# A change to a kernel

A Trainium2 kernel in Tile. Each change is traced through the code before it is run; then its result is given, and at the end why.

## The inputs

From the reference program:

~~~python
D_MODEL = 1024
BATCH = 1
SEQ = 1024
DEPTH = 1
D_RG = D_MODEL
RG_BLOCK_W = 256
RG_BLOCKS = D_RG // RG_BLOCK_W
CONV_W = 4
RG_C = 8.0
HG_EXPAND = 128
HG_HEADS = D_MODEL // HG_EXPAND
HG_DK = HG_EXPAND
HG_DV = D_MODEL // HG_HEADS
HG_CHUNK = 32
F_MIN = 1e-30
D_FF = 4 * D_MODEL
NORM_EPS = 1e-6
SPLIT_SIZES = (D_RG, D_RG, HG_HEADS * HG_DK, HG_HEADS * HG_DK, HG_HEADS * HG_DV, HG_HEADS * HG_DV, D_MODEL, D_MODEL)
D_IN = sum(SPLIT_SIZES)
SPLIT_POINTS = tuple(np.cumsum(SPLIT_SIZES)[:-1].tolist())
kernel_name = 'hybrid_rglru_hgrn2_gated_trunk'
_drawn_inputs = setup_inputs
def setup_inputs(seed: int = 0) -> dict:
    key = jax.random.key(seed)
    ks = jax.random.split(key, 20)
    f32 = jnp.float32
    nrm = lambda k, shape, scale: jax.random.normal(k, shape, f32) * scale
    a_c = jax.random.uniform(ks[10], (DEPTH, D_RG), f32, minval=0.9, maxval=0.999)
    a0 = a_c ** (1.0 / RG_C)
    lam = jnp.log(a0) - jnp.log1p(-a0)
    return {
        'x': jax.random.normal(ks[0], (BATCH, SEQ, D_MODEL), f32),
        'lb_logits': nrm(ks[1], (DEPTH, HG_HEADS * HG_DK), 0.1),
        'norm_mix': 1.0 + nrm(ks[2], (DEPTH, D_MODEL), 0.02),
        'w_in': nrm(ks[3], (DEPTH, D_MODEL, D_IN), D_MODEL ** -0.5),
        'conv_w': nrm(ks[4], (DEPTH, CONV_W, D_RG), CONV_W ** -0.5),
        'conv_b': nrm(ks[5], (DEPTH, D_RG), 0.02),
        'w_r': nrm(ks[6], (DEPTH, RG_BLOCKS, RG_BLOCK_W, RG_BLOCK_W), RG_BLOCK_W ** -0.5),
        'b_r': nrm(ks[7], (DEPTH, D_RG), 0.02),
        'w_i': nrm(ks[8], (DEPTH, RG_BLOCKS, RG_BLOCK_W, RG_BLOCK_W), RG_BLOCK_W ** -0.5),
        'b_i': nrm(ks[9], (DEPTH, D_RG), 0.02),
        'lam': lam,
        'hg_norm': 1.0 + nrm(ks[11], (DEPTH, HG_DV), 0.02),
        'w_out': nrm(ks[12], (DEPTH, D_MODEL, D_MODEL), D_MODEL ** -0.5),
        'norm_mlp': 1.0 + nrm(ks[13], (DEPTH, D_MODEL), 0.02),
        'w_up': nrm(ks[14], (DEPTH, D_MODEL, D_FF), D_MODEL ** -0.5),
        'w_down': nrm(ks[15], (DEPTH, D_FF, D_MODEL), D_FF ** -0.5),
        'norm_final': 1.0 + nrm(ks[16], (D_MODEL,), 0.02),
    }
def setup_inputs(seed=0):
    import zlib
    import numpy as np
    out = dict(_drawn_inputs(seed))
    spreads = {}
    factors = {'norm_mix': 4.769,
     'b_r': 49.143,
     'b_i': 40.889,
     'hg_norm': 21.941,
     'norm_mlp': 13.672,
     'norm_final': 8.175,
     'conv_b': 4.785}
    for name, (base, spread) in spreads.items():
        noise = np.random.default_rng([zlib.crc32(name.encode()), seed]).standard_normal(out[name].shape)
        drawn = base * np.exp(spread * noise) if base else spread * noise
        out[name] = __import__('jax').numpy.asarray(drawn.astype(out[name].dtype))
    for name, factor in factors.items():
        out[name] = (out[name] * factor).astype(out[name].dtype)
    return out
~~~

## The kernel

This version passes the check below. Parts that the changes do not touch are left out, as marked.

~~~python
from contextlib import ExitStack
import numpy as np
import concourse.bass as bass
import concourse.tile as tile
from concourse import mybir
from concourse._compat import with_exitstack
from concourse.masks import make_identity
F32 = mybir.dt.float32
F32R = mybir.dt.float32r
U8 = mybir.dt.uint8
AF = mybir.ActivationFunctionType
ALU = mybir.AluOpType
PSUM = bass.MemoryType.PSUM
DRAM = bass.MemoryType.DRAM
P = 128
D = 1024
S = 1024
T = 512
NC = S // T
NPAIR = 4
EPS = 1e-6
F_MIN = 1e-30
GELU_C = 0.7978845608028654
GROUPS = {"xa": 0, "ga": 1, "q": 2, "f": 3, "v": 4, "g": 5, "ma": 6, "mb": 7}
ORDER = ("xa", "q", "f", "rg", "g", "mb", "ga", "ma")
N_PAIR_TILES = 15
MIX_TILES = NPAIR * N_PAIR_TILES
OUT_TILES = 8
V_TILES = 4
QUADS = 16
LEVELS = (2, 8)
PV_LB, PV_CB, PV_BR, PV_BI, PV_LAM, PV_CW, PV_HG = 0, 8, 16, 24, 32, 40, 72
PV_N = 73
@with_exitstack
def trunk(ctx: ExitStack, tc: tile.TileContext, x, xt1, wts, mlp, pv, gains, mask_f, mask_u, out):
    nc = tc.nc
    V, A, G, PE = nc.vector, nc.scalar, nc.gpsimd, nc.tensor
    const = ctx.enter_context(tc.tile_pool(name="const", bufs=1))
    wp = ctx.enter_context(tc.tile_pool(name="wp", bufs=1))
    ps = ctx.enter_context(tc.tile_pool(name="ps", bufs=1, space=PSUM))
    dram = ctx.enter_context(tc.tile_pool(name="dram", bufs=1, space=DRAM))
    def opened(name, **how):
        cm = tc.tile_pool(name=name, bufs=1, reuse_waits="tile", **how)
        return cm.__enter__(), lambda: cm.__exit__(None, None, None)
    a2y, close_y = opened("a2y")
    a2h, close_h = opened("a2h")
    def bank(tag, name):
        return ps.tile([P, 512], F32, tag=tag, name=name, bufs={"pj": 4, "sc": 2, "hg": 2}[tag])
    seq = []
    for c in range(NC):
        for p in range(NPAIR):
            if p % 2 == 0:
                at = MIX_TILES + OUT_TILES + p // 2 * V_TILES
                seq += list(range(at, at + V_TILES))
            seq += list(range(p * N_PAIR_TILES, (p + 1) * N_PAIR_TILES))
        seq += list(range(MIX_TILES, MIX_TILES + OUT_TILES))
    seq += [MIX_TILES + i for i in (4, 2, 3)]
    ready, made = {}, [0]
    in_order, pe_order = [True], [False]
    def keep(ins):
        if in_order[0]:
            tc.keep_in_program_order(ins)
        return ins
    def split(src, h, lo, engine=V):
        keep(A.copy(h, src))
        keep(engine.tensor_tensor(out=lo, in0=src, in1=h.bitcast(F32), op=ALU.subtract))
    def raw_tile(name):
        return wp.tile([P, 1024], F32, tag="raw", name=name, bufs=4)
    def load_w(i):
        raw = raw_tile(f"raw{i}")
        nc.sync.dma_start(raw, wts[i])
        return raw
    def split_w(i, raw, engine=V):
        h = wp.tile([P, 1024], F32R, tag="w", name=f"wH{i}", bufs=6)
        lo = wp.tile([P, 1024], F32R, tag="w", name=f"wL{i}", bufs=6)
        with tc.high_priority(400):
            split(raw, h, lo, engine)
        return h, lo
    raws = []
    def fill_w(n, engine=V):
        while made[0] < min(n, len(seq)):
            i = seq[made[0]]
            raw = raws.pop(0) if raws else load_w(i)
            ready[made[0]] = split_w(i, raw, engine)
            made[0] += 1
    def get_w(i, ahead=2):
        fill_w(i + ahead + 1)
        return ready.pop(i)
    used = [0]
    def next_w(more=True, ahead=2):
        used[0] += 1
        return get_w(used[0] - 1, ahead) if more else ready.pop(used[0] - 1)
    def mm3(o, ah, al, bh, bl, first, last, goes_on=False):
        how = {"skip_group_check": True} if goes_on else {}
        for a, b, begin, end in ((ah, bl, first, False), (ah, bh, False, False), (al, bh, False, last)):
            ins = PE.matmul(o, a, b, start=begin, stop=end, **how)
            if in_order[0] or pe_order[0]:
                tc.keep_in_program_order(ins)
    ones = const.tile([P, 2, P], F32, tag="ones", name="ones")
    V.memset(ones[:, 0, :], 1.0)
    A.activation(ones[:, 1, 0:1], ones[:, 0, 0:1], AF.Sqrt)
    gcol = ones[:, 1, 8 : 8 + D // P]
    ident = const.tile([P, P], F32, tag="ident", name="ident")
    make_identity(nc, ident)
    pvt = const.tile([P, PV_N], F32, tag="pvt", name="pvt")
    eps_t = const.tile([P, 1], F32, tag="eps", name="eps_t")
    G.memset(eps_t, EPS)
    mhalf = const.tile([P, 8], F32, tag="mhalf", name="mhalf")
    G.memset(mhalf, -0.5)
    def gain_tile(i):
        g = const.tile([P, D], F32, tag="gain", name=f"gain{i}", bufs=1)
        nc.scalar.dma_start(g, gains[i : i + 1, :].to_broadcast([P, D]))
        return g
    def norm_rows(xt, xn, gain, name):
        r = const.tile([P, 1], F32, tag="rstd", name=f"rstd_{name}", bufs=4)
        keep(A.activation(xn, xt, AF.Square, scale=D**-0.5, accum_out=r))
        keep(V.tensor_scalar(r, r, EPS, None, op0=ALU.add))
        keep(G.tensor_tensor(out=r, in0=r, in1=mhalf[:, 0:1], op=ALU.pow))
        keep(V.scalar_tensor_tensor(xn, xt, r[:, 0:1], gain, op0=ALU.mult, op1=ALU.mult))
    def transposed(xn, dst, tt, name):
        for h in range(2):
            pt = bank("hg", f"xT_{name}_{h}")
            for k in range(4):
                keep(PE.transpose(pt[:, k * P : (k + 1) * P], xn[:, (4 * h + k) * P : (4 * h + k + 1) * P], ident))
            cut = slice(tt * P, (tt + 1) * P)
            split(pt.rearrange("p (k t) -> p k t", k=4), dst[0][h][:, :, cut], dst[1][h][:, :, cut])
    def a2_set(pool, name):
        return [
            [pool.tile([P, 4, T], F32R, tag="a2", name=f"{name}{q}{h}", bufs=4) for h in range(2)] for q in ("H", "L")
        ]
    def kt(set_, k):
        return set_[0][k // 4][:, k % 4, :], set_[1][k // 4][:, k % 4, :]
    xt_cm = tc.tile_pool(name="xt", bufs=2)
    xt_pool = xt_cm.__enter__()
    def tile_x(name):
        return xt_pool.tile([P, D], F32, tag="xt", name=name)
    x2d = [dram.tile([P, D], F32, tag=f"x2_{t}", name=f"x2_{t}") for t in range(8)]
    gain0 = []
    mix = tc.tile_pool(name="mix", bufs=1)
    m = mix.__enter__()
    def mt(tag, name, shape=(P, T), dt=F32, bufs=1):
        return m.tile(list(shape), dt, tag=tag, name=name, bufs=bufs)
    mf = mt("mf", "mf", (P, 64))[:, 0:32]
    mu = mt("mu", "mu", (P, 7, 8, 32), U8)
    def small_inputs():
        nc.sync.dma_start(pvt, pv[:, 0:PV_N])
        nc.sync.dma_start(mf, mask_f)
        mu32 = mt("sn", "mu32", (P, 6, P)).rearrange("p a b -> p (a b)")[:, : 7 * 32]
        mu32 = mu32.rearrange("p (i b t) -> p i b t", i=7, b=1)
        nc.sync.dma_start(mu32, mask_u)
        return mu32
    par = const.tile([P, 8, 8], F32, tag="par", name="par")
    lbl = pvt[:, PV_LB : PV_LB + 8]
    lam = pvt[:, PV_LAM : PV_LAM + 8]
    lb, omlb, sp4 = par[:, 0, :], par[:, 1, :], par[:, 2, :]
    t3, t4, t5, t6 = (par[:, i, :] for i in range(3, 7))
    def parameters():
        tc.keep_in_program_order(V.tensor_tensor(out=t3, in0=lbl, in1=lbl, op=ALU.max))
        V.tensor_tensor(out=t3, in0=lbl, in1=t3, op=ALU.subtract)
        A.activation(t4, t3, AF.Sigmoid, scale=-1.0)
        A.activation(t3, t3, AF.Sigmoid)
        V.reciprocal(t4, t4)
        V.tensor_tensor(out=t3, in0=t3, in1=t4, op=ALU.mult)
        V.reciprocal(t4, t3)
        V.tensor_tensor(out=t3, in0=t3, in1=t4, op=ALU.mult)
        V.tensor_tensor(out=lb, in0=t3, in1=t3, op=ALU.subtract)
        V.tensor_scalar(lb, lb, 0.0, 1.0, op0=ALU.max, op1=ALU.min)
        V.tensor_scalar(omlb, lb, -1.0, 1.0, op0=ALU.mult, op1=ALU.add)
        V.tensor_scalar(t3, lam, -1.0, None, op0=ALU.mult)
        V.tensor_tensor(out=t4, in0=t3, in1=lam, op=ALU.min)
        A.activation(t4, t4, AF.Sigmoid)
        V.tensor_scalar(t5, t4, -1.0, 2.0, op0=ALU.mult, op1=ALU.add)
        V.reciprocal(t5, t5)
        V.tensor_tensor(out=t4, in0=t4, in1=t5, op=ALU.mult)
        V.tensor_tensor(out=t5, in0=t4, in1=t4, op=ALU.mult)
        V.tensor_scalar(t6, t5, 1.0 / 17, 1.0 / 15, op0=ALU.mult, op1=ALU.add)
        for n in (13, 11, 9, 7, 5, 3, 1):
            V.tensor_tensor(out=t6, in0=t6, in1=t5, op=ALU.mult)
            V.tensor_scalar(t6, t6, 1.0 / n, None, op0=ALU.add)
        V.tensor_tensor(out=t6, in0=t6, in1=t4, op=ALU.mult)
        V.tensor_scalar(t3, t3, 0.0, None, op0=ALU.max)
        V.scalar_tensor_tensor(t3, t6, 2.0, t3, op0=ALU.mult, op1=ALU.add)
        V.tensor_scalar(sp4, t3, 4.0, None, op0=ALU.mult)
    xcar = const.tile([P, 8, 3], F32, tag="xcar", name="xcar")
    G.memset(xcar, 0.0)
    hcar = const.tile([P, 8], F32, tag="hcar", name="hcar")
# ... lines 187 to 191 left out
    X_TAGS = ("g1", "g2", "on", "xc")
    turned_in, factors = [], []
    def second_rows():
        r = mt("hssq", "rs1", (P, 8), bufs=2)[:, 0:4]
        factors.append(r)
        for j, tag in enumerate(("xcH", "xcL", "f", "kk")):
            turned_in.append(mt(tag, f"xT1{j}", (P, 2, T)))
        for tt in range(4):
            rows = tile_x(f"x{4 + tt}")
            ins = nc.sync.dma_start(rows, x[(4 + tt) * P : (5 + tt) * P, :])
            if tt < 2:
                tc.keep_in_program_order(ins)
            if tt < 3:
                nc.sync.dma_start(turned_in[tt], xt1[tt])
            A.activation(rows, rows, AF.Square, scale=D**-0.5, accum_out=r[:, tt : tt + 1])
        nc.sync.dma_start(turned_in[3], xt1[3])
    def second_factors():
        diag = mt("rr", "rs1diag")
        r = factors[0]
        tc.keep_in_program_order(V.tensor_scalar(r, r, EPS, None, op0=ALU.add))
        G.tensor_tensor(out=r, in0=r, in1=mhalf[:, 0:4], op=ALU.pow)
        for tt in range(4):
            V.tensor_scalar(diag[:, tt * P : (tt + 1) * P], ident, r[:, tt : tt + 1], None, op0=ALU.mult)
        return diag
    def second_norm(diag):
        dst = a2_set(a2h, "hT1")
        everywhere = bank("hg", "rs1")
        for tt in range(4):
            cut = slice(tt * P, (tt + 1) * P)
            PE.matmul(everywhere[:, cut], ones[:, 0, :], diag[:, cut], start=True, stop=True)
        for j in range(4):
            for k in range(2):
                rows, u = turned_in[j][:, k, :], 2 * j + k
                V.scalar_tensor_tensor(rows, rows, gcol[:, u : u + 1], everywhere, op0=ALU.mult, op1=ALU.mult)
            part = slice(2 * (j % 2), 2 * (j % 2) + 2)
            split(turned_in[j], dst[0][j // 2][:, part, :], dst[1][j // 2][:, part, :])
        hT.append(dst)
    def opening():
        dst = a2_set(a2h, "hT0")
        hT.append(dst)
        nc.scalar.dma_start(gcol, pv[:, PV_N : PV_N + D // P])
        diag = mt("seg", "g0diag", (P, 1536))[:, 0:D]
        xts = [mt(X_TAGS[tt], f"x{tt}", (P, D)) for tt in range(4)]
        for what in ("x0", "w0", "x1", "w1", "w2", "x2", "x3"):
            i = int(what[1])
            if what[0] == "x":
                nc.sync.dma_start(xts[i], x[i * P : (i + 1) * P, :])
            else:
                raws.append(load_w(seq[i]))
        warm = bank("pj", "warm")
        def pace(n):
            for _ in range(n):
                keep(PE.matmul(warm[:, 0:P], ones[:, 0, :], ones[:, 0, :], start=True, stop=True))
        pace(7)
        g = const.tile([P, D], F32, tag="gain", name="gain0", bufs=1)
        gain0.append(g)
        pg = [bank("sc", f"gain_ps{h}") for h in range(2)]
        for h in range(2):
            cols = slice(h * 512, (h + 1) * 512)
            block = lambda a, b: (a.unsqueeze(b)).to_broadcast([P, 4, P])
            d4 = diag[:, cols].rearrange("p (c t) -> p c t", c=4)
            keep(V.tensor_tensor(out=d4, in0=block(ident, 1), in1=block(gcol[:, 4 * h : 4 * h + 4], 2), op=ALU.mult))
            keep(PE.matmul(pg[h], ones[:, 0, :], diag[:, cols], start=True, stop=True))
        halves = [slice(0, 512), slice(512, 1024)]
        xns, rs = {}, {}
        def inverse(tt):
            keep(V.reciprocal(rs[tt], rs[tt]))
        def stats(tt, whole=True):
            xns[tt] = mt("f" if tt % 2 == 0 else "tmp", f"xn0{tt}", (P, D))
            r = rs[tt] = const.tile([P, 1], F32, tag="rstd", name=f"rstd_x0{tt}", bufs=4)
            keep(A.activation(xns[tt], xts[tt], AF.Square, scale=D**-0.5, accum_out=r))
            keep(A.activation(r, r, AF.Sqrt, bias=eps_t))
            if whole:
                inverse(tt)
        def scaled(tt):
            for h in range(2):
                xn, xt = xns[tt][:, halves[h]], xts[tt][:, halves[h]]
                keep(V.scalar_tensor_tensor(xn, xt, rs[tt][:, 0:1], pg[h], op0=ALU.mult, op1=ALU.mult))
        pp = [bank("pj", f"pv_00_{tt}") for tt in range(4)]
        w = []
        def product(tt, j, part):
            for k in (2 * j, 2 * j + 1):
                hh, hl = (a[:, tt * P : (tt + 1) * P] for a in kt(dst, k))
                wh, wl = (a[:, k % 2 * 512 : (k % 2 + 1) * 512] for a in w[j])
                for n, (a, b) in enumerate(((hh, wh), (hl, wh)) if part == "h" else ((hh, wl),)):
                    keep(PE.matmul(pp[tt], a, b, start=(k, n, part) == (0, 0, "h"), stop=False))
        stats(0)
        scaled(0)
        fill_w(1, G)
        stats(1, False)
        transposed(xns[0], dst, 0, "x00")
        inverse(1)
        scaled(1)
        fill_w(2, G)
        fill_w(3)
        w.extend(next_w(False) for _ in range(3))
        for tt in range(4):
            for j, part in ((0, "h"), (0, "l"), (1, "h"), (2, "h")):
                product(tt, j, part)
            if tt < 3:
                transposed(xns[tt + 1], dst, tt + 1, f"x0{tt + 1}")
            if tt < 2:
                stats(tt + 2)
                scaled(tt + 2)
            for j in (1, 2):
                product(tt, j, "l")
        in_order[0] = False
        for h in range(2):
            A.copy(g[:, halves[h]], pg[h])
        return pp
    def project(c, name, at=(), do=None):
        pp = [bank("pj", f"pj_{name}_{s}") for s in range(2)]
        for half in range(2):
            wh, wl = next_w()
            for k in range(4):
                hh, hl = kt(hT[c], 4 * half + k)
                for s in range(2):
                    cols = slice(k * 256 + s * P, k * 256 + (s + 1) * P)
                    mm3(pp[s], wh[:, cols], wl[:, cols], hh, hl, half == 0 and k == 0, half == 1 and k == 3)
                    if 8 * half + 2 * k + s in at:
                        do()
        return pp
    def project_v(c, name, begun):
        v = mt("v", f"v_{name}", (P, 4, 512))
        pp = begun or [bank("pj", f"pv_{name}_{tt}") for tt in range(4)]
        def product(tt, j, w):
            cut = slice(tt * P, (tt + 1) * P)
            for k in (2 * j, 2 * j + 1):
                hh, hl = kt(hT[c], k)
                cols = slice(k % 2 * 512, (k % 2 + 1) * 512)
                mm3(pp[tt], hh[:, cut], hl[:, cut], w[0][:, cols], w[1][:, cols], k == 0, k == 7)
        for j in range(3 if begun else 0, V_TILES):
            w = next_w()
            for tt in range(4):
                product(tt, j, w)
        for tt in range(4):
            A.copy(v[:, tt, :], pp[tt])
        return v
    def conv(c, p, pp):
        xc = mt("xc", f"xc{c}{p}", (P, 2, T))
        for s in range(2):
            u = 2 * p + s
            xp = mt("xp", f"xp{c}{u}", (P, T + 64), bufs=2)
            V.tensor_copy(xp[:, 0:3], xcar[:, u, :])
            A.copy(xp[:, 3 : T + 3], pp[s])
            A.activation(
                xc[:, s, :],
                pp[s],
                AF.Identity,
                bias=pvt[:, PV_CB + u : PV_CB + u + 1],
                scale=pvt[:, PV_CW + 24 + u : PV_CW + 25 + u],
            )
            for j in range(3):
# ... lines 345 to 355 left out
        xl = mt("xcL", f"xcL{c}{p}", (P, 2, T), F32R)
        split(xc, xh, xl)
        return xc, xh, xl
    def rg_lru(c, p, xc, xh, xl):
        wh, wl = next_w()
        hs = mt("h", f"h{c}{p}", (P, 2, T))
        for s in range(2):
            u = 2 * p + s
            pr, pi = bank("pj", f"pr{c}{u}"), bank("pj", f"pi{c}{u}")
            for o, k0 in ((pr, 0), (pi, 2)):
                for k in range(2):
                    cols = slice((k0 + k) * 256 + s * P, (k0 + k) * 256 + (s + 1) * P)
                    mm3(o, wh[:, cols], wl[:, cols], xh[:, k, :], xl[:, k, :], k == 0, k == 1)
            w = mt("rw", f"rw{c}{u}")
            A.activation(w, pr, AF.Sigmoid, bias=pvt[:, PV_BR + u : PV_BR + u + 1])
            A.activation(w, w, AF.Tanh, scale=sp4[:, u : u + 1])
            ig = mt("ri", f"ri{c}{u}")
            A.activation(ig, pi, AF.Sigmoid, bias=pvt[:, PV_BI + u : PV_BI + u + 1])
            V.tensor_scalar(w, w, 0.0, None, op0=ALU.max)
            rec = mt("rr", f"rr{c}{u}")
            V.tensor_scalar(rec, w, 1.0, None, op0=ALU.add)
            V.reciprocal(rec, rec)
            A.activation(w, w, AF.Sqrt)
            V.tensor_tensor(out=ig, in0=ig, in1=xc[:, s, :], op=ALU.mult)
            V.scalar_tensor_tensor(w, w, 2.0, rec, op0=ALU.mult, op1=ALU.mult)
# ... lines 381 to 387 left out
    def q_of(c, p, pp):
        q1 = mt("q1", f"q1{c}{p}", (P, 1792))[:, 0:1536].rearrange("p (a b) -> p a b", b=3)
        sg = mt("tmp", f"sq{c}{p}", (P, 2, T))
        r2 = lambda a: a.rearrange("p (a b) -> p a b", b=2)
        for s in range(2):
            b = slice(256 * s, 256 * s + 256)
            A.activation(sg[:, s, :], pp[s], AF.Sigmoid)
            V.tensor_tensor(out=q1[:, b, 0:2], in0=r2(sg[:, s, :]), in1=r2(pp[s]), op=ALU.mult)
        return q1
    def f_of(c, p, pp):
        ff = mt("f", f"f{c}{p}", (P, 2 * T))
        kk = mt("kk", f"kk{c}{p}", (P, 2 * T))
        for s in range(2):
            u = 2 * p + s
            f, k = ff[:, s * T : (s + 1) * T], kk[:, s * T : (s + 1) * T]
            A.activation(f, pp[s], AF.Sigmoid)
            A.activation(k, pp[s], AF.Sigmoid, scale=-1.0)
            V.tensor_scalar(f, f, omlb[:, u : u + 1], lb[:, u : u + 1], op0=ALU.mult, op1=ALU.add)
            V.tensor_scalar(k, k, omlb[:, u : u + 1], None, op0=ALU.mult)
        V.tensor_scalar(ff, ff, F_MIN, 1.0, op0=ALU.max, op1=ALU.min)
        return ff, kk
    def hgrn(c, p, q1, f, kk, v):
        nm = f"{c}{p}"
        mul = lambda o, a, b: V.tensor_tensor(out=o, in0=a, in1=b, op=ALU.mult)
        mul(q1[:, :, 2], q1[:, :, 1], f[:, 1::2])
        dd = mt("dd", f"dd{nm}", (P, 8, 32))
        kb = mt("kb", f"kb{nm}", (P, 2 * T))
        turn = tc.keep_in_program_order
        def small(o, a, b):
            turn(PE.matmul(o, a, b, start=True, stop=True))
        def blocks(keys, rhs, name):
            pt = bank("sc", f"sc{name}_{nm}")[:, : 8 * 48].rearrange("p (n t) -> p n t", n=8)
            for n in range(8):
                for b in range(4):
                    k = 4 * n + b
                    small(pt[32 * b : 32 * b + 32, n, :], keys[:, 32 * k : 32 * k + 32], rhs(k))
            return pt
        def first_level(pt):
            pt = pt.rearrange("p n (a b) -> p n a b", b=3)
            d2 = dd.rearrange("p n (a b) -> p n a b", b=2)
            mf2 = mf.rearrange("p (a b) -> p a b", b=2).unsqueeze(1)
            mul(d2, pt[:, :, :, 0:2], mf2.to_broadcast([P, 8, 16, 2]))
            V.copy_predicated(dd[:, :, 1::2], mu[:, 0, :, 1::2], pt[:, :, :, 2])
        def level(li, cw, pt):
            pt = pt.rearrange("p n (a x) -> p (n a) x", x=6 * cw)
            dg = dd.rearrange("p n (a x) -> p (n a) x", x=4 * cw)
            for d, a in ((1, 0), (2, 3), (3, 5)):
                w = (4 - d) * cw
                m_ = mu[:, 3 * li + d, :, :].rearrange("p n (a x) -> p (n a) x", x=4 * cw)
                V.copy_predicated(dg[:, :, d * cw :], m_[:, :, d * cw :], pt[:, :, a * cw : a * cw + w])
        seg = mt("seg", f"seg{nm}", (P, 1536))
        f4 = f.rearrange("p (a b c) -> p a b c", b=4, c=2)
        qa = mt("qa", f"qa{nm}", (P, 1792)).rearrange("p (a b c) -> p a b c", b=7, c=2)
        mul(
            qa[:, :, 0:4, :],
            q1.rearrange("p (a b) c -> p a b c", b=4)[:, :, :, 0:3:2],
            f4[:, :, :, 0:1].to_broadcast([P, 128, 4, 2]),
        )
        mul(kb[:, 0::2], kk[:, 0::2], f[:, 1::2])
        A.copy(kb[:, 1::2], kk[:, 1::2])
        t4 = seg[:, 0:512]
        mul(t4, f[:, 0::2], f[:, 1::2])
        qb = mt("q1", f"qb{nm}", (P, 1792)).rearrange("p (a b) -> p a b", b=56)
        off = 512
        def take(n):
            nonlocal off
            off += n
            return seg[:, off - n : off]
# ... lines 456 to 521 left out
        before = t16[:, :, 0:1].unsqueeze(3).to_broadcast([P, 8, 2, 32])
        after = t16[:, :, 1:2].to_broadcast([P, 8, 32])
# ... lines 524 to 556 left out
        def step(s, n):
            kv = pkvs[s][:, n * P : (n + 1) * P]
            at = 4 * s + n
            if c == 0 and n == 0:
                V.tensor_copy(state(s, 1), kv)
            else:
                V.scalar_tensor_tensor(
                    state(s, n + 1), state(s, n), t128[:, at : at + 1], kv, op0=ALU.mult, op1=ALU.add
                )
# ... lines 566 to 597 left out
        rs = mt("hrs", f"hrs{nm}", (P, 8), bufs=2)
        G.tensor_tensor(out=rs, in0=ssq, in1=mhalf, op=ALU.pow)
        mul(on, on, rs.unsqueeze(2).to_broadcast([P, 8, P]))
        return on
    def gates(c, p, h, scores, dst):
        on = []
        def go_on():
            with tc.high_priority(300):
                try:
                    next(scores)
                except StopIteration as end:
                    on.append(end.value)
        next(scores)
        pg = project(c, f"g{c}{p}")
# ... lines 612 to 619 left out
        V.tensor_tensor(out=g2, in0=g2, in1=t, op=ALU.mult)
# ... lines 621 to 629 left out
        V.tensor_scalar(t, t, 0.044715, 1.0, op0=ALU.mult, op1=ALU.add)
        V.tensor_tensor(out=t, in0=t, in1=g1, op=ALU.mult)
        A.activation(t, t, AF.Tanh, scale=GELU_C)
        V.scalar_tensor_tensor(g1, t, 1.0, g1, op0=ALU.add, op1=ALU.mult)
# ... lines 634 to 644 left out
        V.scalar_tensor_tensor(g1, g1, 0.5, h, op0=ALU.mult, op1=ALU.mult)
        for s in range(2):
            V.tensor_tensor(out=t[:, s, :], in0=g1[:, s, :], in1=t[:, s, :], op=ALU.mult)
            V.tensor_tensor(out=t[:, s, :], in0=t[:, s, :], in1=g2[:, s, :], op=ALU.add)
            split(t[:, s, :], *kt(dst, 2 * p + s))
    def out_proj(c, ys, res, done, between=lambda: None):
        for hf in range(2):
            pp = [bank("pj", f"po{c}{hf}{tt}") for tt in range(4)]
# ... lines 653 to 668 left out
    def res0(tt, hf):
        return rows0[tt][:, hf * 512 : (hf + 1) * 512]
    def done0(tt, hf, xs):
        nc.sync.dma_start(x2d[tt][:, hf * 512 : (hf + 1) * 512], xs)
    xnd = [dram.tile([P, D], F32, tag=f"xn_{t}", name=f"xn_{t}") for t in range(4)]
    def early_norm(tt):
        xn = tile_x(f"xna_h{tt}")
        norm_rows(rows0[tt], xn, gain1, f"h{tt}")
        nc.sync.dma_start(xnd[tt], xn)
    sumd = [dram.tile([P, 2, 1024], F32, tag=f"sum{q}", name=f"sum{q}") for q in range(2)]
    def early_sums(q):
        ta, tb = tile_x(f"qa{q}"), tile_x(f"qb{q}")
        nc.sync.dma_start(ta, mlp[q, 0])
        nc.sync.dma_start(tb, mlp[q, 1])
        (a11, a21), (a12, a22) = ((t[:, 0:512], t[:, 512:1024]) for t in (ta, tb))
        V.tensor_tensor(out=a22, in0=a21, in1=a22, op=ALU.add)
        V.tensor_tensor(out=a21, in0=a21, in1=a11, op=ALU.add)
        V.tensor_tensor(out=a11, in0=a22, in1=a11, op=ALU.add)
        V.tensor_tensor(out=a12, in0=a11, in1=a12, op=ALU.add)
        for k, half in ((0, a22), (1, a11), (2, a21), (3, a12)):
            nc.sync.dma_start(sumd[q][:, k // 2, k % 2 * 512 : (k % 2 + 1) * 512], half)
# ... lines 690 to 722 left out
    PLAN = (
# ... lines 724 to 726 left out
    BANK = {"X": "pj", "Y": "sc", "Z": "hg"}
    def combos(b11, b21, b22, b12):
        V.tensor_tensor(out=b11, in0=b11, in1=b12, op=ALU.subtract)
        V.tensor_tensor(out=b12, in0=b22, in1=b12, op=ALU.subtract)
        V.scalar_tensor_tensor(b22, b11, -1.0, b22, op0=ALU.mult, op1=ALU.subtract)
        V.scalar_tensor_tensor(b21, b22, -1.0, b21, op0=ALU.mult, op1=ALU.subtract)
    pad, close_pad = opened("pad", side="right")
    pad.tile([P, 56], F32, tag="pad", name="pad")
    h2p = [opened(f"h2{i}", side="right") for i in range(4)]
    HOME = {"T4": 0, "B22": 0, "T3": 0, "B21": 1, "n2": 2, "t1": 2, "B11": 3}
    n2p, close_n2 = opened("n2")
    hop = {
        o: [h2p[HOME[o]][0].tile([P, 4, T], F32R, tag=o + q, name=f"h2{o}{q}") for q in ("H", "L")]
        for _, _, o in PLAN
        if o != "T4"
    }
    def rows_tile(tag, name):
        return n2p.tile([P, D], F32, tag=tag, name=name)
    x2s, xna, xns = {}, {}, {}
    for tt in (2, 0, 1):
        xna[tt] = rows_tile(f"a{tt}", f"xna{tt}")
    for tt in range(2):
        xns[tt] = rows_tile(f"n{tt}", f"xn_h{4 + tt}")
    for tt in range(2):
        x2s[tt] = rows_tile(f"s{tt}", f"x2s{tt}")
    xna[3] = rows_tile("a3", "xna3")
    for what in ("a0", "a1", "s0", "s1", "a2", "a3"):
        tt = int(what[1])
        if what[0] == "a":
            nc.sync.dma_start(xna[tt], xnd[tt])
        else:
            nc.sync.dma_start(x2s[tt], x[(4 + tt) * P : (5 + tt) * P, :])
    def cut(tt):
        return slice(tt * P, (tt + 1) * P)
    def op_split(src, o, tt, engine=V):
        split(src.rearrange("p (k t) -> p k t", k=4), hop[o][0][:, :, cut(tt)], hop[o][1][:, :, cut(tt)], engine)
    def turned(xn, tag, name, pin):
        for h in range(2):
            pt = bank(tag, f"xT_{name}_{h}")
            for k in range(4):
                t = PE.transpose(pt[:, k * P : (k + 1) * P], xn[:, (4 * h + k) * P : (4 * h + k + 1) * P], ident)
                if pin:
                    tc.keep_in_program_order(t)
            A.copy(xn[:, h * 512 : (h + 1) * 512], pt)
    def early_half(tt):
        turned(xna[tt], "hg", f"h{tt}", True)
        op_split(xna[tt][:, 0:512], "B11", tt)
        op_split(xna[tt][:, 512:1024], "B21", tt)
    sums_of = {}
    def stats(tt, hf):
        cols = slice(hf * 512, (hf + 1) * 512)
        first = tt not in sums_of
        if first:
            sums_of[tt] = const.tile([P, 2], F32, tag="ossq", name=f"ssq_h{4 + tt}", bufs=8)
        r = sums_of[tt]
        xn = xns[tt]
        mine = r[:, 0:1] if first else r[:, 1:2]
        A.activation(xn[:, cols], x2s[tt][:, cols], AF.Square, scale=D**-0.5, accum_out=mine)
        if not first:
            V.tensor_scalar(mine, mine, r[:, 0:1], EPS, op0=ALU.add, op1=ALU.add)
            G.tensor_tensor(out=mine, in0=mine, in1=mhalf[:, 0:1], op=ALU.pow)
            V.scalar_tensor_tensor(xn, x2s[tt], mine, gain1, op0=ALU.mult, op1=ALU.mult)
    def parts(tt):
        return [t[tt][:, h * 512 : (h + 1) * 512] for t in (xna, xns) for h in range(2)]
    def late_rows(tt, tag, pin):
        turned(xns[tt], tag, f"h{4 + tt}", pin)
# ... lines 793 to 813 left out
    for part in range(2):
# ... lines 815 to 822 left out
        done = {(tt, hf): 0 for tt in tts for hf in range(2)}
        def unit(hf, j, rows):
            for tt in rows:
                if (tt, hf) not in pp:
# ... lines 827 to 840 left out
        for i, (hf, j) in enumerate(units):
# ... lines 842 to 845 left out
            if part == 0 and i in (4, 5):
                k = i - 4
                w = h2p[HOME["T4"]][0].tile([P, 2, 1024], F32R, tag="T4" + "HL"[k], name=f"wE{k}")
# ... lines 849 to 871 left out
            if part == 1 and i == 5:
                hop["T4"] = [
                    h2p[HOME["T4"]][0].tile([P, 4, T], F32R, tag="T4" + q, name=f"h2T4{q}") for q in ("H", "L")
# ... lines 875 to 878 left out
    def load_quad(i, raws=raw_tile):
        raw_q[i] = [raws(f"q{i}{h}") for h in range(2)]
        for h in range(2):
            nc.sync.dma_start(raw_q[i][h], mlp[i, h])
    def quad_steps(i, pools, raws=raw_tile):
# ... lines 884 to 898 left out
        def single():
            many = 3 if pools[0] is w1p else 2
            t = pools[0].tile([P, 2, 512], F32R, tag="w1", name=f"wA11{i}", bufs=many)
            split(raw_q[i][0][:, 0:512], t[:, 0, :], t[:, 1, :])
            ops["A11"] = (t[:, 0, :], t[:, 1, :])
        def pair(src, names):
            def go():
                h, lo = (pools[1].tile([P, 1024], F32R, tag="w", name=f"w{names[0]}{i}{q}", bufs=6) for q in "HL")
                split(src(), h, lo)
                for j, o in enumerate(names):
                    cols = slice(j * 512, (j + 1) * 512)
                    ops[o] = (h[:, cols], lo[:, cols])
            return go
        def one(o, t):
            cols = slice(512, 1024) if o == "A22" else slice(0, 512)
            split(raw_q[i][0 if o == "A11" else 1][:, cols], t[:, 0, :], t[:, 1, :])
            ops[o] = (t[:, 0, :], t[:, 1, :])
# ... lines 916 to 923 left out
    work, b_of, bank_of, e_of = {}, {}, {}, {}
    def products(q, step, inside=lambda k: None):
        bk, wo, ho = PLAN[step]
        first = (q, bk) not in bank_of
        if first:
            bank_of[q, bk] = bank(BANK[bk], f"u{bk}{q}")
        o = bank_of[q, bk]
        wh, wl = ops_w[q][wo]
        hh, hl = hop[ho]
        for k in range(4):
            cols = slice(k * P, (k + 1) * P)
            mm3(o, wh[:, cols], wl[:, cols], hh[:, k, :], hl[:, k, :], first and k == 0, k == 3, not first)
            inside(k)
    w_first = [a2y.tile([P, 4, 512], F32R, tag="a2", name=f"wA1{j}", bufs=4) for j in range(2)]
# ... lines 938 to 949 left out
    def last_rows(k):
        if k in (1, 3):
            tt = 2 + k // 2
            nc.sync.dma_start(x2d[4 + tt], x2s[tt])
            late_rows(tt, "sc", True)
# ... lines 955 to 958 left out
    e_first = a2y.tile([P, 4, T], F32, tag="a2", name="e0_01", bufs=4)
    for o in ("t1", "n2", "T3", "B22", "T4"):
        for tt in (2, 3):
# ... lines 962 to 971 left out
    U_GROUPS = (("B11", "B21"), ("B22",), ("t1", "T4"), ("n2", "T3"))
    u_d = {
        (q, g): dram.tile([P, 2 * len(g) * T], F32, tag=f"u{q}{g[0]}", name=f"u{q}{g[0]}")
# ... lines 975 to 978 left out
    def u_tile(pool, q, g, many):
        t = pool.tile([P, 2, len(g), T], F32R, tag=f"u{len(g)}", name=f"u{q}{g[0]}", bufs=many[len(g) - 1])
        u_ops[q].update({o: (t[:, 0, j, :], t[:, 1, j, :]) for j, o in enumerate(g)})
        return t
    def hidden(q, step):
        products(q, step)
        emptied(q, step)
    def emptied(q, step):
        if q not in b_of:
            b_of[q] = up.tile([P, 4, T], F32, tag="b", name=f"b{q}", bufs=2)
        o, b = bank_of[q, PLAN[step][0]], b_of[q]
        if step < 3:
            early = q < 2 and step == 0
            e_of[q, step] = e_first[:, q, :] if early else up.tile([P, T], F32, tag="e", name=f"e{step}_{q}", bufs=4)
# ... lines 993 to 1004 left out
        def made(g, src):
            t = u_tile(pool, q, g, many)
            split(src, t[:, 0], t[:, 1])
            if not keep_it:
                nc.sync.dma_start(u_d[q, g], t.rearrange("p a b c -> p (a b c)").bitcast(F32))
# ... lines 1010 to 1018 left out
    work[1]["one"]("A22", w1p.tile([P, 2, 512], F32R, tag="w1", name="wA22_1", bufs=3))
    for q in range(QUADS):
# ... lines 1021 to 1023 left out
        for step in range(7):
# ... lines 1025 to 1035 left out
            for k in {2: ("sums", "a", "b"), 5: ("c",), 6: ("d",)}.get(step, ()):
                if n > QUADS and k == "d":
                    pair = [wp.tile([P, 1024], F32R, tag="w", name=f"wA22{n}{j}", bufs=6) for j in range(2)]
# ... lines 1039 to 1041 left out
            if n > QUADS and step == 3:
                work[n]["one"]("A12", w1p.tile([P, 2, 512], F32R, tag="w1", name=f"wA12{n}", bufs=3))
        if q < QUADS - 1:
            hidden_ops(q, ust, (1, 3), q == QUADS - 2)
    for _, close in reversed(h2p):
# ... lines 1047 to 1075 left out
    x2 = [(acc0, acc1)[t // 4].tile([P, D], F32, tag="acc", name=f"acc{t}", bufs=4) for t in range(8)]
    def raw_late(name):
        return late_raw.tile([P, 1024], F32, tag="raw", name=name, bufs=4)
    def load_u(q, pool, many):
        u_ops[q] = {}
        for g in U_GROUPS:
            t = u_tile(pool, q, g, many)
            nc.sync.dma_start(t.rearrange("p a b c -> p (a b c)").bitcast(F32), u_d[q, g])
    n_kb = QUADS // 2
    order = [QUADS - 2, QUADS - 1] + list(range(QUADS - 2))
# ... lines 1086 to 1092 left out
    for t in (0, 4, 1, 5, 2, 6, 3, 7):
        nc.scalar.dma_start(x2[t], x2d[t])
    gain2 = gain_tile(2)
    ADDS = (
# ... lines 1097 to 1100 left out
    def finish(t, hf, whole):
        cols = slice(hf * 512, (hf + 1) * 512)
        if t not in ssqs:
            ssqs[t] = const.tile([P, 2], F32, tag="ossq", name=f"ossq{t}", bufs=8)
        mine, other = ssqs[t][:, hf : hf + 1], ssqs[t][:, 1 - hf : 2 - hf]
        junk = raw_tile(f"junk{t}{hf}")
        A.activation(junk[:, 0:512], x2[t][:, cols], AF.Square, accum_out=mine)
        if not whole:
            A.activation(mine, mine, AF.Identity, bias=eps_t, scale=1.0 / D)
            G.tensor_tensor(out=x2[t][:, cols], in0=x2[t][:, cols], in1=gain2[:, cols], op=ALU.mult)
        else:
            A.activation(mine, mine, AF.Sqrt, bias=other, scale=1.0 / D)
            V.reciprocal(mine, mine)
            V.scalar_tensor_tensor(x2[t][:, cols], x2[t][:, cols], mine, gain2[:, cols], op0=ALU.mult, op1=ALU.mult)
            tc.keep_in_program_order(nc.sync.dma_start(out[t * P : (t + 1) * P, cols], x2[t][:, cols]))
            cols = slice((1 - hf) * 512, (2 - hf) * 512)
            A.activation(x2[t][:, cols], x2[t][:, cols], AF.Copy, scale=mine)
            tc.keep_in_program_order(nc.sync.dma_start(out[t * P : (t + 1) * P, cols], x2[t][:, cols]))
    for kb in range(n_kb):
        last = kb + 1 == n_kb
        qs = order[2 * kb : 2 * kb + 2]
        for half in range(2):
# ... lines 1123 to 1130 left out
            for step, (bk, wo, uo), prs in [
                (i, plan, prs) for prs in ([(pr,) for pr in pairs] if alone else [pairs]) for i, plan in enumerate(PLAN)
            ]:
                for pr in prs:
                    first = (bk, pr) not in banks
                    if first:
                        banks[bk, pr] = bank(BANK[bk], f"d{bk}{kb}{pr}")
                    cut = slice(pr * P, (pr + 1) * P)
                    for i, q in enumerate(qs):
                        wh, wl = ops_w[QUADS + q][wo]
                        uh, ul = u_ops[q][uo]
                        in_order[0] = alone
                        mm3(banks[bk, pr], uh[:, cut], ul[:, cut], wh, wl, first and i == 0, i == 1, not first)
                        in_order[0] = False
                for pr in prs:
                    _, ci, cj, op = ADDS[step]
                    dst = x2[pr + 4 * cj][:, ci * 512 : (ci + 1) * 512]
                    V.tensor_tensor(out=dst, in0=dst, in1=banks[bk, pr], op=op)
                    if last and step >= 3:
                        finish(pr + 4 * cj, ci, step >= 5)
# ... lines 1151 to 1158 left out
def _pairs(w):
    n = w.shape[1] // 256
    t = w.reshape(2, 4, P, n, 256).transpose(3, 0, 2, 1, 4)
    return t.reshape(n, 2, P, 1024)
def _weights(w_in, w_r, w_i, w_out):
    tiles = []
    win = _pairs(w_in)
    for p in range(NPAIR):
        for name in ORDER:
            if name == "rg":
                r = np.concatenate([w_r[p].reshape(2, P, 256), w_i[p].reshape(2, P, 256)])
                tiles.append(r.transpose(1, 0, 2).reshape(1, P, 1024))
            else:
                tiles.append(win[GROUPS[name] * 4 + p])
    wo = w_out.reshape(4, 2, P, 2, 512).transpose(3, 0, 2, 1, 4)
    tiles.append(wo.reshape(8, P, 1024))
    at = GROUPS["v"] * 1024
    wv = w_in[:, at : at + 1024].reshape(4, 2, P, 2, 512).transpose(3, 0, 2, 1, 4)
    tiles.append(wv.reshape(8, P, 1024))
    return np.ascontiguousarray(np.concatenate(tiles))
def _mlp_quads(w_up, w_down):
    order = [(0, 0), (1, 0), (0, 1), (1, 1)]
    up = w_up.reshape(2, 4, P, QUADS, 2, P).transpose(3, 4, 0, 2, 1, 5)
    up = np.stack([up[:, i, j].reshape(QUADS, P, 512) for i, j in order], axis=1)
    down = w_down.reshape(QUADS, 2, P, 2, 512).transpose(0, 3, 1, 2, 4)
    down = np.stack([down[:, i, j] for i, j in order], axis=1)
    both = np.concatenate([up, down]).reshape(2 * QUADS, 2, 2, P, 512).transpose(0, 1, 3, 2, 4)
    return np.ascontiguousarray(both.reshape(2 * QUADS, 2, P, 1024))
def _masks():
    s = (np.arange(P) % 32)[:, None]
    t = np.arange(32)[None, :]
    mu = np.zeros((P, 7, 1, 32), np.float32)
    mu[:, 0, 0, :] = (t % 2 == 1) & (s == t - 1)
    for i, c in enumerate(LEVELS):
        for d in (1, 2, 3):
            mu[:, 3 * i + d, 0, :] = (s // (4 * c) == t // (4 * c)) & (s // c == t // c - d)
    return (s == t).astype(np.float32), mu
def kernel(
    x, lb_logits, norm_mix, w_in, conv_w, conv_b, w_r, b_r, w_i, b_i, lam, hg_norm, w_out, norm_mlp, w_up, w_down,
    norm_final,
):
    import concourse.bacc as _bacc
    from concourse.bass_utils import run_bass_kernel_spmd as _run
    asf = lambda a: np.asarray(a)
    wts = _weights(asf(w_in)[0], asf(w_r)[0], asf(w_i)[0], asf(w_out)[0])
    rows = [asf(lb_logits)[0], asf(conv_b)[0], asf(b_r)[0], asf(b_i)[0], asf(lam)[0]] + [asf(conv_w)[0, j] for j in range(4)]
    pv = [r.reshape(8, P) for r in rows] + [asf(hg_norm)[0].reshape(1, P), asf(norm_mix)[0].reshape(8, P)]
    pv = np.concatenate(pv)
    mf, mu = _masks()
    arrays = {
        "x_in": np.ascontiguousarray(asf(x)[0]),
        "xt_in": np.ascontiguousarray(asf(x)[0, T:].T.reshape(4, 2, P, T).transpose(0, 2, 1, 3)),
        "wts_in": wts,
        "mlp_in": _mlp_quads(asf(w_up)[0], asf(w_down)[0]),
        "pv_in": np.ascontiguousarray(pv.T),
        "gains_in": np.ascontiguousarray(np.stack([asf(norm_mix)[0], asf(norm_mlp)[0], asf(norm_final)])),
        "maskf_in": mf,
        "masku_in": mu,
    }
    nc = _bacc.Bacc("TRN2", target_bir_lowering=False, num_devices=1, dynamic_dma_scratch_size=1024)
    args = [nc.dram_tensor(n, a.shape, mybir.dt.from_np(a.dtype), kind="ExternalInput").ap() for n, a in arrays.items()]
    o = nc.dram_tensor("y_out", (S, D), F32, kind="ExternalOutput").ap()
    with tile.TileContext(nc) as tc:
        trunk(tc, *args, o)
    r = _run(nc, [arrays], core_ids=[0])
    return r.results[0]["y_out"].reshape(1, S, D)
~~~

## The check

Each version is built for the chip and then run in the instruction-level simulator with its race detector on. The run must end, and the outputs must be finite and agree with the reference within bounds. A version can fail by a data race, a semaphore race, a deadlock, NaN or inf, wrong values, a read of memory that it has not written, or a refusal by the build. The simulator fills memory that was never written with NaN and refuses most reads of bytes that still belong to an earlier tile. Tile gives a tile its slot at its first write; tiles of one tag take their slots in the order in which the code first writes them, while other ready work may be reordered; a deadlock over slots is found when the kernel is built.

## Change 1, to the kernel above

~~~diff
--- before.py
+++ after.py
@@ -32,7 +32,7 @@
 PV_LB, PV_CB, PV_BR, PV_BI, PV_LAM, PV_CW, PV_HG = 0, 8, 16, 24, 32, 40, 72
 PV_N = 73
 @with_exitstack
-def trunk(ctx: ExitStack, tc: tile.TileContext, x, xt1, wts, mlp, pv, gains, mask_f, mask_u, out):
+def trunk(ctx: ExitStack, tc: tile.TileContext, x, xt0, xt1, wts, mlp, pv, gains, mask_f, mask_u, out):
     nc = tc.nc
     V, A, G, PE = nc.vector, nc.scalar, nc.gpsimd, nc.tensor
     const = ctx.enter_context(tc.tile_pool(name="const", bufs=1))
@@ -109,7 +109,7 @@
     G.memset(mhalf, -0.5)
     def gain_tile(i):
         g = const.tile([P, D], F32, tag="gain", name=f"gain{i}", bufs=1)
-        nc.scalar.dma_start(g, gains[i : i + 1, :].to_broadcast([P, D]))
+        tc.keep_in_program_order(nc.scalar.dma_start(g, gains[i : i + 1, :].to_broadcast([P, D])))
         return g
     def norm_rows(xt, xn, gain, name):
         r = const.tile([P, 1], F32, tag="rstd", name=f"rstd_{name}", bufs=4)
@@ -117,13 +117,6 @@
         keep(V.tensor_scalar(r, r, EPS, None, op0=ALU.add))
         keep(G.tensor_tensor(out=r, in0=r, in1=mhalf[:, 0:1], op=ALU.pow))
         keep(V.scalar_tensor_tensor(xn, xt, r[:, 0:1], gain, op0=ALU.mult, op1=ALU.mult))
-    def transposed(xn, dst, tt, name):
-        for h in range(2):
-            pt = bank("hg", f"xT_{name}_{h}")
-            for k in range(4):
-                keep(PE.transpose(pt[:, k * P : (k + 1) * P], xn[:, (4 * h + k) * P : (4 * h + k + 1) * P], ident))
-            cut = slice(tt * P, (tt + 1) * P)
-            split(pt.rearrange("p (k t) -> p k t", k=4), dst[0][h][:, :, cut], dst[1][h][:, :, cut])
     def a2_set(pool, name):
         return [
             [pool.tile([P, 4, T], F32R, tag="a2", name=f"{name}{q}{h}", bufs=4) for h in range(2)] for q in ("H", "L")
@@ -230,74 +223,102 @@
         dst = a2_set(a2h, "hT0")
         hT.append(dst)
         nc.scalar.dma_start(gcol, pv[:, PV_N : PV_N + D // P])
-        diag = mt("seg", "g0diag", (P, 1536))[:, 0:D]
-        xts = [mt(X_TAGS[tt], f"x{tt}", (P, D)) for tt in range(4)]
-        for what in ("x0", "w0", "x1", "w1", "w2", "x2", "x3"):
+        cols = [mt(X_TAGS[tt], f"xT0{tt}", (P, 8, P)) for tt in range(4)]
+        rows = [mt(tag, f"x{tt}", (P, D)) for tt, tag in enumerate(("f", "tmp", "kk", "h"))]
+        for what in ("x0", "t0", "w0", "x1", "w1", "t1", "w2", "x2", "t2", "x3", "t3"):
             i = int(what[1])
             if what[0] == "x":
-                nc.sync.dma_start(xts[i], x[i * P : (i + 1) * P, :])
+                nc.sync.dma_start(rows[i], x[i * P : (i + 1) * P, :])
+            elif what[0] == "t":
+                nc.sync.dma_start(cols[i], xt0[i].rearrange("p (k t) -> p k t", k=8))
             else:
                 raws.append(load_w(seq[i]))
         warm = bank("pj", "warm")
+        everywhere = bank("sc", "rs0")
+        diag = mt("seg", "rs0diag", (P, 1536))[:, 0:T]
+        rs = {}
         def pace(n):
             for _ in range(n):
                 keep(PE.matmul(warm[:, 0:P], ones[:, 0, :], ones[:, 0, :], start=True, stop=True))
-        pace(7)
-        g = const.tile([P, D], F32, tag="gain", name="gain0", bufs=1)
-        gain0.append(g)
-        pg = [bank("sc", f"gain_ps{h}") for h in range(2)]
-        for h in range(2):
-            cols = slice(h * 512, (h + 1) * 512)
-            block = lambda a, b: (a.unsqueeze(b)).to_broadcast([P, 4, P])
-            d4 = diag[:, cols].rearrange("p (c t) -> p c t", c=4)
-            keep(V.tensor_tensor(out=d4, in0=block(ident, 1), in1=block(gcol[:, 4 * h : 4 * h + 4], 2), op=ALU.mult))
-            keep(PE.matmul(pg[h], ones[:, 0, :], diag[:, cols], start=True, stop=True))
-        halves = [slice(0, 512), slice(512, 1024)]
-        xns, rs = {}, {}
+        def cut(tt):
+            return slice(tt * P, (tt + 1) * P)
+        def squares(tt):
+            r = rs[tt] = const.tile([P, 1], F32, tag="rstd", name=f"rstd_x0{tt}", bufs=4)
+            keep(A.activation(rows[tt], rows[tt], AF.Square, scale=D**-0.5, accum_out=r))
+        def root(tt):
+            keep(A.activation(rs[tt], rs[tt], AF.Sqrt, bias=eps_t))
         def inverse(tt):
             keep(V.reciprocal(rs[tt], rs[tt]))
-        def stats(tt, whole=True):
-            xns[tt] = mt("f" if tt % 2 == 0 else "tmp", f"xn0{tt}", (P, D))
-            r = rs[tt] = const.tile([P, 1], F32, tag="rstd", name=f"rstd_x0{tt}", bufs=4)
-            keep(A.activation(xns[tt], xts[tt], AF.Square, scale=D**-0.5, accum_out=r))
-            keep(A.activation(r, r, AF.Sqrt, bias=eps_t))
-            if whole:
-                inverse(tt)
-        def scaled(tt):
+            keep(V.tensor_scalar(diag[:, cut(tt)], ident, rs[tt][:, 0:1], None, op0=ALU.mult))
+        def carried(tt):
+            keep(PE.matmul(everywhere[:, cut(tt)], ones[:, 0, :], diag[:, cut(tt)], start=True, stop=True))
+        def weighted(h):
+            c4 = cols[0][:, 4 * h : 4 * h + 4, :]
+            g4 = gcol[:, 4 * h : 4 * h + 4].unsqueeze(2).to_broadcast([P, 4, P])
+            keep(V.tensor_tensor(out=c4, in0=c4, in1=g4, op=ALU.mult))
+        def scaled(tt, h):
+            c4 = cols[tt][:, 4 * h : 4 * h + 4, :]
+            if tt == 0:
+                e4 = everywhere[:, cut(tt)].unsqueeze(1).to_broadcast([P, 4, P])
+                keep(V.tensor_tensor(out=c4, in0=c4, in1=e4, op=ALU.mult))
+                return
+            for k in range(4):
+                u = 4 * h + k
+                keep(
+                    V.scalar_tensor_tensor(
+                        c4[:, k, :], c4[:, k, :], gcol[:, u : u + 1], everywhere[:, cut(tt)], op0=ALU.mult, op1=ALU.mult
+                    )
+                )
+        def parted(tt):
             for h in range(2):
-                xn, xt = xns[tt][:, halves[h]], xts[tt][:, halves[h]]
-                keep(V.scalar_tensor_tensor(xn, xt, rs[tt][:, 0:1], pg[h], op0=ALU.mult, op1=ALU.mult))
+                split(cols[tt][:, 4 * h : 4 * h + 4, :], dst[0][h][:, :, cut(tt)], dst[1][h][:, :, cut(tt)])
         pp = [bank("pj", f"pv_00_{tt}") for tt in range(4)]
         w = []
         def product(tt, j, part):
             for k in (2 * j, 2 * j + 1):
-                hh, hl = (a[:, tt * P : (tt + 1) * P] for a in kt(dst, k))
+                hh, hl = (a[:, cut(tt)] for a in kt(dst, k))
                 wh, wl = (a[:, k % 2 * 512 : (k % 2 + 1) * 512] for a in w[j])
                 for n, (a, b) in enumerate(((hh, wh), (hl, wh)) if part == "h" else ((hh, wl),)):
                     keep(PE.matmul(pp[tt], a, b, start=(k, n, part) == (0, 0, "h"), stop=False))
-        stats(0)
-        scaled(0)
+        squares(0)
+        root(0)
+        weighted(0)
+        inverse(0)
+        pace(12)
+        carried(0)
+        pace(3)
+        weighted(1)
         fill_w(1, G)
-        stats(1, False)
-        transposed(xns[0], dst, 0, "x00")
+        squares(1)
+        scaled(0, 0)
+        scaled(0, 1)
+        parted(0)
+        root(1)
         inverse(1)
-        scaled(1)
         fill_w(2, G)
-        fill_w(3)
-        w.extend(next_w(False) for _ in range(3))
+        w.extend(next_w(False) for _ in range(2))
         for tt in range(4):
-            for j, part in ((0, "h"), (0, "l"), (1, "h"), (2, "h")):
+            product(tt, 0, "h")
+            if tt == 0:
+                carried(1)
+                for h in range(2):
+                    scaled(1, h)
+                fill_w(3)
+                w.append(next_w(False))
+            for j, part in ((0, "l"), (1, "h"), (2, "h")):
                 product(tt, j, part)
             if tt < 3:
-                transposed(xns[tt + 1], dst, tt + 1, f"x0{tt + 1}")
+                parted(tt + 1)
             if tt < 2:
-                stats(tt + 2)
-                scaled(tt + 2)
+                squares(tt + 2)
+                root(tt + 2)
+                inverse(tt + 2)
+                carried(tt + 2)
+                for h in range(2):
+                    scaled(tt + 2, h)
             for j in (1, 2):
                 product(tt, j, "l")
         in_order[0] = False
-        for h in range(2):
-            A.copy(g[:, halves[h]], pg[h])
         return pp
     def project(c, name, at=(), do=None):
         pp = [bank("pj", f"pj_{name}_{s}") for s in range(2)]
@@ -1207,6 +1228,7 @@
     mf, mu = _masks()
     arrays = {
         "x_in": np.ascontiguousarray(asf(x)[0]),
+        "xt0_in": np.ascontiguousarray(asf(x)[0, :T].reshape(4, P, 8, P).transpose(0, 3, 2, 1).reshape(4, P, D)),
         "xt_in": np.ascontiguousarray(asf(x)[0, T:].T.reshape(4, 2, P, T).transpose(0, 2, 1, 3)),
         "wts_in": wts,
         "mlp_in": _mlp_quads(asf(w_up)[0], asf(w_down)[0]),
~~~

### Trace

1. Hunks, in order.
 - `trunk` gains the parameter `xt0`.
 - `gain_tile` pins its DMA on the scalar queue (tag "gain", one slot).
 - `transposed` goes away, and with it the two "hg" banks per call in the opening.
 - `opening` loads token rows into tags f, tmp, kk, h and channel-major columns into g1, g2, on, xc. It uses "sc" bank `rs0`, a `rs0diag` in seg, and new helpers; `gain0`'s tile and its two "sc" banks are gone.
 - `kernel` adds `xt0_in` with shape (4, 128, 1024).

2. Does the argument order still match? `arrays` is now x_in, xt0_in, xt_in, wts_in, mlp_in, pv_in, gains_in, maskf_in, masku_in. The signature reads `x, xt0, xt1, wts, mlp, pv, gains, mask_f, mask_u`. Nine against nine, in the same order, then `out`.

3. Layout of `xt0`. `x[:T]` is reshaped to (tile 4, token 128, k 8, channel 128); `transpose(0, 3, 2, 1)` gives (tile, channel, k, token). `xt0[i].rearrange("p (k t) -> p k t", k=8)` therefore puts channel 128k+p of token t at partition p. `gcol[p, k]` comes from `norm_mix.reshape(8, P)` transposed, so it holds the gain of channel 128k+p. `parted` sends k = 4h..4h+3 to `dst[.][h][:, :, cut(tt)]`, and `kt(dst, k)` reads `[k // 4][:, k % 4, :]`. For k=5 both give h=1, index 1.

4. Arithmetic of the factor. `squares` accumulates mean(x²) into `rs[tt]`, one partition per token. `root` gives sqrt(mean + eps), and `inverse` its reciprocal, then `diag[:, cut(tt)] = ident * rs`. `carried` computes ones.T @ diag, so `everywhere[m, t] = rs[t]` for each m. For tt=0, `weighted(0)` and `weighted(1)` multiply by the gain once each, and `scaled(0, h)` multiplies by the factor. For tt=1..3, `weighted` is not called, and `scaled` applies `gcol` and `everywhere` together. Each half is scaled exactly once by both: tt=0 before the loop, tt=1 inside tt==0, tt=2 and 3 from `if tt < 2`.

5. Is every part ready before its product? `parted(0)` precedes the loop; `parted(tt + 1)` runs in trips 0, 1, 2, after `scaled(tt + 1)`. In trip 0 `scaled(1, h)` comes before `parted(1)`; `scaled(2)` in trip 0 comes before `parted(2)` in trip 1; `scaled(3)` in trip 1 before `parted(3)` in trip 2. Trip 3 multiplies only.

6. Weights. `fill_w(1, G)` makes ready[0], `fill_w(2, G)` ready[1], and two `next_w(False)` pop 0 and 1. `product(0, 0, "h")` needs only w[0]. Then `fill_w(3)` and `w.append(next_w(False))` supply w[2] before `product(0, 2, "h")`. The "w" tag holds 3×2 = 6 tiles in 6 slots; raw holds 3 of 4. After the opening, used = made = 3, as before.

7. PSUM slots. "pj" has four: `warm` is first written by `pace(12)`, and pp[0..2] take the other three. pp[3] is first written in trip 3 and waits for `warm` to be released; the last `warm` matmul is in `pace(3)`, ahead of all products on the PE. "sc" holds just `rs0`, where two tiles stood before. No wait runs backwards.

8. Does `start=True` in `carried(1)` harm columns 0..127 of the same bank? The Trainium skill's PSUM page says first_mm clears bits over the bank, not data. Every `carried` is a lone matmul, so no partial sum is open there. The accumulations of pp[tt] are in other banks; their first matmul is (k=0, n=0, "h"), and the rest use start False, continued in `project_v` from j=3 with k=6, 7.

9. A bank conflict between PE writing `everywhere[:, 128:256]` and Vector reading `[:, 0:128]`? The columns differ but the bank is the same, and the PSUM page calls that a collision. Both accesses belong to one tile `everywhere`, and Tile's bank-level dependencies serialize two engines in one bank of a tensor. `carried(1)` waits for `scaled(0, 1)`, `carried(2)` for `scaled(1, 1)`.

10. Do pinned orders plus those waits form a circle? Scalar: squares0, root0, copy w0, squares1, two copies of parted0, root1, copy w1, copy w2, copies of parted1, squares2, root2. Vector: weighted0, inverse0 with diag0, weighted1, scaled00, scaled01, subtractions of parted0, inverse1, scaled1, subtraction w2, subtractions of parted1, inverse2, scaled2. PE: pace 12, carried0, pace 3, product(0,0,"h"), carried1, the other h products and (0,"l"), carried2, late l products.
 carried0 needs diag0, which needs root0. scaled0 needs carried0; parted0's copies need scaled0; root1 follows them and inverse1 needs root1. carried1 needs inverse1, and product(0,0,"h") ahead of it needs parted0 and copy w0. Every edge points to an earlier program point, so a circle is excluded.

11. Operands. `scaled(0, h)` has SBUF and one PSUM input, broadcast over a middle dimension of 4; shapes [128,4,128] match. For tt>0, in0 is SBUF, the scalar is `gcol[:, u:u+1]` in SBUF, in1 is the PSUM slice [128,128]. One PSUM tensor each, allowed. `weighted` has two SBUF inputs, both from partition 0. The fp32 `ones` and `diag` matmul matches the form in `second_norm`. GpSimd touches just SBUF in `fill_w(…, G)`.

12. Unwritten bytes? `gcol` is written by the scalar DMA before `weighted(0)` in code; `ident`, `eps_t` and `ones[:, 0, :]` are written before `opening`. `diag` and `everywhere` are read only in slices already written. `warm` is never read.

13. Tag reuse in mix. rows and cols are 1024 floats; f, kk, h, tmp, xc also have printed 1024-float users, so those slots need no growth. `f_of` later takes f and kk: its first write into kk waits for `squares(2)`, the last access of x2, and f for `squares(0)`. Those precede it and need nothing of it. `h` is next written by `rg_lru`, after `squares(3)`.

14. `gain0` and `gain_tile`. The printed lines only append to `gain0` and never read it; omitted lines are untouched, so no judgement on them. `gain1` now takes a free slot. The DMA of `gain_tile(2)` waits for `gain1`'s readers, of which the printed ones are in `early_norm` and `stats`, well before it in program order; pinning adds only an edge from earlier scalar work. No printed call of `transposed` remains: the later code uses `turned`.

15. Weighing. No fault emerges in layout, ordering, slots or operands. The riskiest new access is `carried(tt)` writing the bank that `scaled` reads, closed by both using the one tile `everywhere`, under Tile's same-bank ordering. The remaining doubt lies in the schedule over omitted lines after the gain DMA was pinned. The forecast is a pass.

Verdict before the run: it passes the check (chance of passing: 88 in 100).

### Result

The version passed the check. It also gave the right result on a Trainium2 chip.

## Why change 1 passed

A near version read memory that it had not written, or went out of bounds:

~~~text
RuntimeError: Attempt to read data for psum tensor rs0_143 (id: 2) accessed memory that's uninitialized
~~~

From that version to this one:

~~~diff
--- before.py
+++ after.py
@@ -110,5 +110,5 @@
     def gain_tile(i):
         g = const.tile([P, D], F32, tag="gain", name=f"gain{i}", bufs=1)
-        nc.scalar.dma_start(g, gains[i : i + 1, :].to_broadcast([P, D]))
+        tc.keep_in_program_order(nc.scalar.dma_start(g, gains[i : i + 1, :].to_broadcast([P, D])))
         return g
     def norm_rows(xt, xn, gain, name):
@@ -129,4 +129,5 @@
         return xt_pool.tile([P, D], F32, tag="xt", name=name)
     x2d = [dram.tile([P, D], F32, tag=f"x2_{t}", name=f"x2_{t}") for t in range(8)]
+    gain0 = []
     mix = tc.tile_pool(name="mix", bufs=1)
     m = mix.__enter__()
@@ -296,12 +297,13 @@
         inverse(1)
         fill_w(2, G)
-        scaled(1, 0)
-        scaled(1, 1)
-        fill_w(3)
-        w.extend(next_w(False) for _ in range(3))
+        w.extend(next_w(False) for _ in range(2))
         for tt in range(4):
             product(tt, 0, "h")
             if tt == 0:
                 carried(1)
+                for h in range(2):
+                    scaled(1, h)
+                fill_w(3)
+                w.append(next_w(False))
             for j, part in ((0, "l"), (1, "h"), (2, "h")):
                 product(tt, j, part)
~~~

The easiest place to break is the factor bank `everywhere` (`rs0`). `scaled(tt, h)` reads `everywhere[:, cut(tt)]`, and only `carried(tt)` writes those 128 columns.

In this version each write comes first in the code. `carried(0)` stands before `scaled(0, 0)`. In trip 0, `carried(1)` stands directly before `scaled(1, h)`. `carried(tt + 2)` stands before `scaled(tt + 2, h)` in trips 0 and 1.

The near version called `scaled(1, 0)` and `scaled(1, 1)` after `fill_w(2, G)`, before the loop, while `carried(1)` ran only inside trip 0. At that point only columns 0 to 127 had been written, so columns 128 to 255 of `rs0` were read unwritten. The message names `rs0` and uninitialized memory, which fits. The exact instruction is likely the first `scalar_tensor_tensor` of `scaled(1, 0)`, since the message does not name it.

The rule comes from the message and the check: a read of PSUM never written is refused. Tile derives dependencies from the accesses in the order traced, so a read written ahead of its producer gets no wait on it.

The later read of one slice beside the write of the next shares a bank. Tile's same-bank ordering within one tensor serializes that pair.

The trace in hindsight. The forecast was right. The deciding fact, `carried(1)` before `scaled(1, h)`, was only asserted in step 12 ("read only in slices already written"). Step 5 checked `scaled` before `parted`, and step 10 lists `carried1` on the PE without testing it against the read. The trace ranked the same-bank conflict riskiest, which its step 9 closes soundly.

Step 14 is false for this version: "The printed lines only append to `gain0`". The change deletes `gain0.append(g)`; the printed lines only create the empty list.

Step 14's "pinning adds only an edge from earlier scalar work" was a guess, and its `gain0` remark leaves omitted lines open. The pass settles for this version that neither stops the build or the run.

To carry over. When a shared PSUM tile is filled slice by slice by one helper and read by another, match each read's slice to the call that writes it, in code order, for the calls before the loop and for each trip.
